# A change to a kernel

A Trainium2 kernel in Tile for eight cores. Each change is traced through the code before it is run; then its result is given, and at the end why.

## The inputs

From the reference program:

~~~python
D_MODEL = 2048
BATCH = 1
SEQ = 512
DEPTH = 1
GRID_W = 64
R_HEADS = 16
R_HEAD_DIM = 64
R_WIDTH = R_HEADS * R_HEAD_DIM
DECAY_LORA = 64
ICLR_LORA = 64
A_Q_HEADS = 16
A_KV_HEADS = 4
A_HEAD_DIM = 64
A_GROUP = A_Q_HEADS // A_KV_HEADS
A_WIDTH = A_Q_HEADS * A_HEAD_DIM
A_KV_WIDTH = A_KV_HEADS * A_HEAD_DIM
AXIS_DIM = A_HEAD_DIM // 2
Q_BLOCK = 128
ROPE_THETA = 10000.0
N_BRANCHES = 2
NORM_EPS = 1e-6
GN_EPS = 64e-5
SHIFT_SIZES = (R_WIDTH, R_WIDTH, R_WIDTH, 2 * DECAY_LORA, 2 * ICLR_LORA)
SHIFT_WIDTH = 3 * R_WIDTH + 2 * DECAY_LORA + 2 * ICLR_LORA
REST_SIZES = (R_WIDTH, A_WIDTH, A_KV_WIDTH, A_KV_WIDTH, A_WIDTH, N_BRANCHES * D_MODEL)
D_IN = SHIFT_WIDTH + 2 * R_WIDTH // 2 * 1 + 2 * A_WIDTH + 2 * A_KV_WIDTH + N_BRANCHES * D_MODEL - R_WIDTH + R_WIDTH // 1 * 0
kernel_name = "hybrid_rwkv7_axial_gqa_gated_block"
_first_inputs = setup_float32
_narrow_inputs = setup_float32
~~~

The reference program's inputs, by name, type and shape, before any split over the cores:

~~~text
x: bfloat16 [1, 512, 2048]
norm_g: bfloat16 [1, 2048]
w_in: bfloat16 [1, 2048, 11008]
shift_mu: bfloat16 [1, 2, 3328]
w0: bfloat16 [1, 2, 1024]
w_up: bfloat16 [1, 2, 64, 1024]
a0: bfloat16 [1, 2, 1024]
a_up: bfloat16 [1, 2, 64, 1024]
k_k: bfloat16 [1, 1024]
k_a: bfloat16 [1, 1024]
r_k: bfloat16 [1, 1024]
gn_w: bfloat16 [1, 1024]
gn_b: bfloat16 [1, 1024]
q_norm_g: bfloat16 [1, 64]
k_norm_g: bfloat16 [1, 64]
w_branch_rwkv: bfloat16 [1, 1024, 2048]
w_branch_attn: bfloat16 [1, 1024, 2048]
w_out: bfloat16 [1, 2048, 2048]
final_norm_g: bfloat16 [2048]
~~~

## The kernel

This version passes the check below. Parts that the changes do not touch are left out, as marked.

~~~python
from contextlib import ExitStack
import numpy as np
import ml_dtypes
import concourse.bass as bass
import concourse.tile as tile
from concourse import mybir
from concourse.masks import make_identity
BF = mybir.dt.bfloat16
F32 = mybir.dt.float32
ACT = mybir.ActivationFunctionType
ALU = mybir.AluOpType
AX = mybir.AxisListType
ALL = ("core_a", "core_b", "hbm")
GROUPS = [list(range(8))]
T, D, KT = 512, 2048, 16
NC4 = 12
KDEC = float(np.exp(-0.5))
def input_shard_spec():
    return {
        "w0": (None, None, ALL),
        "w_up": (None, None, None, ALL),
        "a0": (None, None, ALL),
# ... lines 23 to 32 left out
    }
def _constants():
    p = np.arange(128)
    ident = np.eye(128)
    blockones = (p[:, None] // 64 == p[None, :] // 64).astype(np.float64)
# ... lines 38 to 50 left out
        before = (q[:, None] < f[None, :]) if d == 0 else (q[:, None] > f[None, :])
        upto = before | (q[:, None] == f[None, :])
        after = (q[:, None] > f[None, :]) if d == 0 else (q[:, None] < f[None, :])
        masks += [-1.0 * before, 1.0 * upto, -1.0 * after]
    eye = (q[:, None] == f[None, :]).astype(np.float64)
# ... lines 56 to 59 left out
    pair = q // 2
    cs = np.concatenate([np.cos(ang)[:, pair].T, np.sin(ang)[:, pair].T], axis=1)
    return cb.astype(ml_dtypes.bfloat16), cs.astype(np.float32)
def kernel(tc, ins, outs):
    nc = tc.nc
    V, A, G, PE, SP = nc.vector, nc.scalar, nc.gpsimd, nc.tensor, nc.sync
    x, w_in, out = ins["x"], ins["w_in"], outs[0]
    pid = nc.partition_id()
    cb_np, cs_np = _constants()
    cb_d = nc.inline_tensor(cb_np, name="cbt")
    cs_d = nc.inline_tensor(cs_np, name="cst")
    stack = ExitStack()
    with stack:
        sb = stack.enter_context(tc.sbuf_pool(name="sb", bufs=1))
        mmp = stack.enter_context(tc.psum_pool(name="mm", bufs=2))
        axp = stack.enter_context(tc.psum_pool(name="aux", bufs=4))
        atp = stack.enter_context(tc.psum_pool(name="atp", bufs=2))
        def S(shape, name, dt=BF, tag=None, bufs=None):
            if tag is None:
                return sb.tile(shape, dt, name=name)
            return sb.tile(shape, dt, name=name, tag=tag, bufs=bufs)
        def aux(shape, dt=F32):
            return axp.tile(shape, dt, name="aux", tag="aux")
        def att(shape, dt=F32):
            return atp.tile(shape, dt, name="att", tag="att")
        A.preload_act_table_set("natural_log_exp_and_others")
        xt = [S([128, D], f"x{i}", tag="c4", bufs=NC4) for i in range(4)]
        prow_g = S([16, 128], "prow_g")
        prow = S([21, 128], "prow")
        mu = ins["shift_mu"]
        ident0 = S([128, 128], "ident0")
        make_identity(nc, ident0[:])
        with tc.manual_schedule(engines={mybir.EngineType.SP}):
            for i in range(4):
                SP.dma_start(out=xt[i][:], in_=x[0, i * 128:(i + 1) * 128, :])
                if i == 0:
                    SP.dma_start(out=prow_g[:], in_=ins["norm_g"][0, :].rearrange("(a p) -> a p", p=128))
        for i in range(2):
            m3 = mu[0, i, 0:3072].rearrange("(j r c) -> j r c", j=3, r=8)
            G.dma_start(out=prow[3 * i:3 * i + 3, :], in_=m3[:, bass.ds(pid, 1), :].rearrange("j r c -> j (r c)"))
            G.dma_start(out=prow[6 + 2 * i:8 + 2 * i, :], in_=mu[0, i, 3072:3328].rearrange("(j c) -> j c", j=2))
        G.dma_start(out=prow[10:12, :], in_=ins["w0"][0])
        G.dma_start(out=prow[12:14, :], in_=ins["a0"][0])
        for i, nm in enumerate(["k_k", "k_a", "r_k", "gn_w", "gn_b"]):
            G.dma_start(out=prow[14 + i:15 + i, :], in_=ins[nm][0:1, :])
        for j, nm in enumerate(["q_norm_g", "k_norm_g"]):
            for e in range(2):
                G.dma_start(out=prow[19 + j:20 + j, 64 * e:64 * e + 64], in_=ins[nm][0:1, :])
        junk = S([128, 1024], "junk", tag="c4", bufs=NC4)
        junk2 = S([128, 1024], "junk2", tag="c4", bufs=NC4)
        def loadw(name, parts, eng=SP):
            n = sum(c for _, c in parts)
            t = S([128, KT, n], name, tag="c4", bufs=NC4)
            o = 0
            for col, c in parts:
                eng.dma_start(out=t[:, :, o:o + c],
                              in_=w_in[0, :, bass.ds(col, c)].rearrange("(k p) c -> p k c", p=128))
                o += c
            return t
        def load2(name, rows, nk=KT):
            ts = []
            for i in range(nk // 8):
                t = S([128, 8, 256], f"{name}{i}", tag="c4", bufs=NC4)
                SP.dma_start(out=t[:], in_=rows[i * 1024:(i + 1) * 1024].rearrange("(k p) c -> p k c", p=128))
                ts.append(t)
            return ts
        w_lora = load2("w_lora", w_in[0, :, 3072:3328])
        w_k = loadw("w_k", [(pid * 128 + 1024, 128)])
        upw = S([128, 2, 128], "upw")
        SP.dma_start(out=upw[:, 0, :], in_=ins["w_up"][0].rearrange("d r c -> (d r) c"))
        SP.dma_start(out=upw[:, 1, :], in_=ins["a_up"][0].rearrange("d r c -> (d r) c"))
        w_r = loadw("w_r", [(pid * 128, 128)])
        cb = S([128, cb_np.shape[1]], "cb")
        SP.dma_start(out=cb[:], in_=cb_d[:, :])
        ident, blockones, center, perm = (cb[:, i * 128:(i + 1) * 128] for i in range(4))
# ... lines 135 to 138 left out
        eye = cb[:, m0 + 384: m0 + 448]
        w_v = loadw("w_v", [(pid * 128 + 2048, 128)])
        w_q = loadw("w_q", [(pid * 128 + 4352, 128)])
        kvh = pid // 2
        w_kv = loadw("w_kv", [(kvh * 64 + 5376, 64), (kvh * 64 + 5632, 64)])
        cs = S([128, 2 * T], "cs", F32, tag="PTc", bufs=1)
        SP.dma_start(out=cs[:], in_=cs_d[:, :])
        cosT, sinT = cs[:, 0:T], cs[:, T:2 * T]
        epsx = S([128, 1], "epsx", F32)
        V.memset(epsx[:], 1e-6)
        epsgn = S([128, 1], "epsgn", F32)
        V.memset(epsgn[:], 64e-5)
        ln220 = S([128, 1], "ln220", F32)
        V.memset(ln220[:], float(10.0 * np.log(2.0)))
        gT = S([128, 16], "gT", F32)
        pg = aux([128, 16], BF)
        PE.transpose(pg[:], prow_g[:], ident0[0:16, 0:16])
        V.tensor_copy(gT[:], pg[:])
        PADC = 2
        hT = S([128, KT, T + 2 * PADC], "hT", tag="hT", bufs=1)
        G.memset(hT[:, :, 0:PADC], 0.0)
        G.memset(hT[:, :, T + PADC:], 0.0)
        ssx = S([128, 4, 2], "ssx", F32)
        rsx = S([128, 4], "rsx", F32)
        for i in range(4):
            A.activation(junk[:], xt[i][:, 0:1024], ACT.Square, accum_out=ssx[:, i, 0:1])
            V.scalar_tensor_tensor(junk2[:], xt[i][:, 1024:2048], 1.0, xt[i][:, 1024:2048], ALU.mult, ALU.mult, accum_out=ssx[:, i, 1:2])
            V.tensor_tensor(rsx[:, i:i + 1], ssx[:, i, 0:1], ssx[:, i, 1:2], ALU.add)
            A.activation(rsx[:, i:i + 1], rsx[:, i:i + 1], ACT.Ln, scale=1.0 / D, bias=epsx[:])
            A.activation(rsx[:, i:i + 1], rsx[:, i:i + 1], ACT.Exp, scale=-0.5)
            V.tensor_scalar(xt[i][:], xt[i][:], rsx[:, i:i + 1], None, ALU.mult)
            lo = PADC + i * 128
            for g in range(2):
                pt = aux([128, 8, 128], BF)
                for k8 in range(8):
                    k = g * 8 + k8
                    PE.transpose(pt[:, k8, :], xt[i][:, k * 128:(k + 1) * 128], ident0[:])
                if g == 0:
                    V.tensor_tensor(hT[:, 0:8, lo:lo + 128], pt[:],
                                    gT[:, 0:8].unsqueeze(2).to_broadcast([128, 8, 128]), ALU.mult)
                else:
                    for k8 in range(8):
                        k = g * 8 + k8
                        A.activation(hT[:, k, lo:lo + 128], pt[:, k8, :], ACT.Copy, scale=gT[:, k:k + 1])
        def proj(ps, w, lo, n, c0_=0, cn=128):
            for k in range(KT):
                PE.matmul(ps, w[:, k, c0_:c0_ + cn] if not isinstance(w, list) else w[k // 8][:, k % 8, c0_:c0_ + cn], hT[:, k, PADC + lo:PADC + lo + n], start=(k == 0), stop=(k == KT - 1))
        def mmt():
            return mmp.tile([128, T], F32, name="mm", tag="mm")
        par = S([128, 21], "par", F32)
        pp = att([128, 22], BF)
        PE.transpose(pp[:, 0:21], prow[:], ident0[0:21, 0:21])
        V.tensor_copy(par[:], pp[:, 0:21])
        def pc(i):
            return par[:, i:i + 1]
        c0 = S([128, 5], "c0", F32)
        V.tensor_tensor(c0[:, 0:3], par[:, 0:3], par[:, 3:6], ALU.add)
        V.tensor_tensor(c0[:, 3:5], par[:, 6:8], par[:, 8:10], ALU.add)
        V.tensor_scalar(c0[:], c0[:], -1.0, 1.0, ALU.mult, ALU.add)
        half = S([128, 6], "half", F32)
        V.tensor_scalar(half[:, 0:4], par[:, 10:14], 0.5, None, ALU.mult)
        V.tensor_scalar(half[:, 4:5], pc(15), 0.5, None, ALU.mult)
        V.tensor_scalar(half[:, 5:6], pc(15), -0.5, 1.0, ALU.mult, ALU.add)
        qg8 = S([128, 1], "qg8", F32)
        V.tensor_scalar(qg8[:], pc(19), 0.125, None, ALU.mult)
        rkb = S([128, 128], "rkb")
        V.tensor_scalar(rkb[:], blockones, pc(16), None, ALU.mult)
        ps_l = aux([128, 2, 66])
        for j in range(2):
            for k in range(KT):
                PE.matmul(ps_l[:, j, :], w_lora[k // 8][:, k % 8, 128 * j:128 * j + 128], hT[:, k, bass.ds(pid * 64 + (PADC - 1), 66)],
                          start=(k == 0), stop=(k == KT - 1))
        lsh = S([128, 2, 64], "lsh", F32)
        lown = S([128, 2, 64], "lown")
        lps = S([128, 2, 66], "lps", F32)
        V.tensor_copy(lps[:], ps_l[:])
        for j in range(2):
            V.tensor_scalar(lsh[:, j, :], lps[:, j, 1:65], c0[:, 3 + j:4 + j], None, ALU.mult)
            V.scalar_tensor_tensor(lsh[:, j, :], lps[:, j, 0:64], pc(6 + j), lsh[:, j, :], ALU.mult, ALU.add)
            V.scalar_tensor_tensor(lsh[:, j, :], lps[:, j, 2:66], pc(8 + j), lsh[:, j, :], ALU.mult, ALU.add)
        A.activation(lown[:, 0, :], lsh[:, 0, :], ACT.Tanh)
        V.tensor_copy(lown[:, 1, :], lsh[:, 1, :])
        lall = S([128, 8, 128], "lall")
        oa_all = S([128, 8, T], "oa_all")
        PAT = "R p f -> S p R f"
        with tc.collective(replica_groups=GROUPS, shared_outs=[lall[:], oa_all[:]], sems=2) as cc1:
            cc1.remote_dma_broadcast_einops(lall[:], lown[:].rearrange("p j t -> p (j t)"), remote_sem=cc1.sems[0], repeat=PAT)
            cc1.wait_inc(cc1.sems[0], 16, acquire=[lall[:]])
        sh = [S([128, T], f"sh{j}", F32, tag="f2", bufs=9) for j in range(3)]
        shb = [S([128, T], f"shb{j}") for j in range(3)]
        for j, w in ((1, w_k), (0, w_r), (2, w_v)):
            ps = mmt()
            proj(ps[:], w, 0, T)
            A.activation(sh[j][:], ps[:], ACT.Copy, scale=c0[:, j:j + 1])
            V.scalar_tensor_tensor(sh[j][:, 1:T], ps[:, 0:T - 1], pc(j), sh[j][:, 1:T], ALU.mult, ALU.add)
            V.scalar_tensor_tensor(shb[j][:, 0:T - 1], ps[:, 1:T], pc(3 + j), sh[j][:, 0:T - 1], ALU.mult, ALU.add)
            V.tensor_copy(shb[j][:, T - 1:T], sh[j][:, T - 1:T])
        rb, kb, vb = shb
        ksqr = S([128, T], "ksqr", tag="b1", bufs=8)
        A.activation(ksqr[:], kb[:], ACT.Square, scale=pc(14))
        inv = [S([128, T], f"inv{i}", F32, tag="f2", bufs=9) for i in range(3)]
        pkk = aux([128, T])
        PE.matmul(pkk[:], blockones, ksqr[:], start=True, stop=True)
        V.tensor_scalar(inv[0][:], pkk[:], 1e-24, None, ALU.max)
        w_zr = loadw("w_zr", [(pid * 128 + 3328, 128)])
        w_za = loadw("w_za", [(pid * 128 + 5888, 128)])
        w_ga = load2("w_ga", w_in[0, :, bass.ds(pid * 256 + 8960, 256)])
        w_gr = load2("w_gr", w_in[0, :, bass.ds(pid * 256 + 6912, 256)])
        (wb_a,) = load2("wb_a", ins["w_branch_attn"][0], 8)
        (wb_r,) = load2("wb_r", ins["w_branch_rwkv"][0], 8)
        w_o = load2("w_o", ins["w_out"][0])
        xo = S([128, 4, 256], "xo")
        SP.dma_start(out=xo[:], in_=x[0, :, bass.ds(pid * 256, 256)].rearrange("(i p) c -> p i c", p=128))
        gf = S([128, 256], "gf")
        SP.dma_start(out=gf[:], in_=ins["final_norm_g"][:].unsqueeze(0).to_broadcast([128, 256]))
        smask = [S([128, T], f"smask{d}") for d in range(2)]
        for d in range(2):
            G.memset(smask[d][:], 1.0)
            edge = 0 if d == 0 else 63
            G.memset(smask[d][:].rearrange("p (n t) -> p n t", t=64)[:, :, edge:edge + 1], 0.0)
        ar, bt, kt_, E1, keff, lws, thas = [], [], [], [], [], [], []
        v3 = lambda t: t[:].rearrange("p (n t) -> p n t", t=64)
        for d in range(2):
            rows = slice(64 * d, 64 * d + 64)
            pw = aux([128, T])
            PE.matmul(pw[:].rearrange("p (r t) -> p r t", r=8), upw[rows, 0, :], lall[rows, :, 0:64], start=True, stop=True)
            lw = S([128, T], f"lw{d}", F32, tag="f2", bufs=9)
            A.activation(lw[:], pw[:], ACT.Tanh, scale=0.5, bias=half[:, d:d + 1])
            lws.append(lw)
        for d in range(2):
            rows = slice(64 * d, 64 * d + 64)
            pa = aux([128, T])
            PE.matmul(pa[:].rearrange("p (r t) -> p r t", r=8), upw[rows, 1, :], lall[rows, :, 64:128], start=True, stop=True)
            tha = S([128, T], f"tha{d}", tag="b1", bufs=8)
            last_tanh = A.activation(tha[:], pa[:], ACT.Tanh, scale=0.5, bias=half[:, 2 + d:3 + d])
            thas.append(tha)
        A.preload_act_table_set("natural_log_exp_and_others")
        A.activation(inv[0][:], inv[0][:], ACT.Ln, scale=float(2.0 ** 20))
        A.activation(inv[0][:], inv[0][:], ACT.Exp, scale=-0.5, bias=ln220[:])
        kkn = S([128, T], "kkn")
        V.scalar_tensor_tensor(kkn[:], kb[:], pc(14), inv[0][:], ALU.mult, ALU.mult)
        for d in range(2):
            lw, tha = lws[d], thas[d]
            V.tensor_scalar(lw[:], lw[:], -0.5 * KDEC, -0.5 * KDEC, ALU.mult, ALU.add)
            cum = S([128, T], f"cum{d}", F32, tag="f2", bufs=9)
            if d == 0:
                V.tensor_tensor_scan(cum[:], smask[0][:], lw[:], 0.0, ALU.mult, ALU.add)
            else:
                V.tensor_tensor_scan(cum[:, ::-1], smask[1][:, ::-1], lw[:, ::-1], 0.0, ALU.mult, ALU.add)
            e1 = S([128, 8, 65], f"e1{d}")
            o = 1 if d == 0 else 0
            G.memset(e1[:, :, 64 * d:64 * d + 1], 1.0)
            A.activation(e1[:, :, o:o + 64], v3(cum), ACT.Exp)
            e2 = S([128, T], f"e2{d}", tag="b1", bufs=8)
            A.activation(e2[:], cum[:], ACT.Exp, scale=-1.0)
            inc, exc = e1[:, :, o:o + 64], e1[:, :, 1 - o:65 - o]
            ar_d = S([128, 2, 8, 64], f"ar{d}")
            sg = S([128, T], f"sg{d}", tag="b1", bufs=8)
            V.tensor_scalar(sg[:], tha[:], 0.5, 0.5, ALU.mult, ALU.add)
            bt_d = S([128, T], f"bt{d}")
            V.tensor_tensor(sg[:], sg[:], kkn[:], ALU.mult)
            V.tensor_tensor(bt_d[:], sg[:], e2[:], ALU.mult)
            V.tensor_tensor(ar_d[:, 0], v3(kkn), exc, ALU.mult)
            V.tensor_tensor(ar_d[:, 1], v3(rb), inc, ALU.mult)
            ke = S([128, T], f"ke{d}")
            G.tensor_scalar(ke[:], tha[:], half[:, 4:5], half[:, 5:6], ALU.mult, ALU.add)
            G.tensor_tensor(ke[:], ke[:], kb[:], ALU.mult)
            kt_d = S([128, T], f"kt{d}")
            (V if d == 0 else G).tensor_tensor(kt_d[:], ke[:], e2[:], ALU.mult)
            ar.append(ar_d); bt.append(bt_d); kt_.append(kt_d); E1.append(e1); keff.append(ke)
        kes = S([128, T], "kes", tag="b1", bufs=8)
        G.tensor_tensor(kes[:], keff[0][:], keff[1][:], ALU.add)
        G.tensor_tensor(kes[:], kes[:], rb[:], ALU.mult)
        pcf = aux([128, T])
        PE.matmul(pcf[:], rkb[:], kes[:], start=True, stop=True)
        cvb = S([128, T], "cvb", F32)
        V.tensor_tensor(cvb[:], pcf[:], vb[:], ALU.mult)
        V.tensor_scalar(cvb[:], cvb[:], pc(18), None, ALU.add)
        vt = S([128, 4, 128], "vt")
        RH = [S([128, 2, 4, 2, 64], f"RH{d}") for d in range(2)]
        btt = [S([128, 4, 128], f"btt{d}") for d in range(2)]
        ktt = [S([128, 4, 128], f"ktt{d}") for d in range(2)]
        def tr4(srcs):
            p_ = aux([128, 4, 128], BF)
            for b in range(4):
                PE.transpose(p_[:, b, :], srcs(b), ident)
            return p_
        p_ = tr4(lambda b: vb[:, b * 128:(b + 1) * 128])
        A.copy(vt[:], p_[:])
        O_loc = S([128, 8, 64], "oloc", F32)
        Rp = [S([128, 8, 64], f"Rp{d}") for d in range(2)]
        PTm = [S([128, 8, 64], f"PTm{d}") for d in range(2)]
        Qh = [S([128, 8, 64], f"Qh{d}", F32) for d in range(2)]
        units = [(h, b, cp) for b in range(4) for cp in range(2) for h in range(2)]
        dunits = [(h, b, cp) for h in range(2) for b in range(4) for cp in range(2)]
        AM, KM, NM, XT = [], [], [], []
# ... lines 335 to 369 left out
        cur = []
# ... lines 371 to 375 left out
        for j in range(5):
            for d in range(2):
                Pc, PTc, Xc = cur[d]
                pP = aux([128, 2, 4, 64])
                for h, b, cp in dunits:
                    PE.matmul(pP[hs(cp), h, b, :], PTc[hs(cp), h, b, :], Pc[hs(cp), h, b, :], start=True, stop=True)
                Pn = S([128, 2, 4, 64], f"P{d}_{j}", tag=f"P{d}", bufs=2)
                A.copy(Pn[:], pP[:])
                PTn = None
                if j < 4:
                    pPT = aux([128, 2, 4, 64])
                    for h, b, cp in dunits:
                        PE.matmul(pPT[hs(cp), h, b, :], Pc[hs(cp), h, b, :], PTc[hs(cp), h, b, :], start=True, stop=True)
                    PTn_t = S([128, 2, 4, 64], f"PT{d}_{j}", tag=f"PT{d}", bufs=2)
                    (A.copy if d == 0 else V.tensor_copy)(PTn_t[:], pPT[:])
                    PTn = PTn_t[:]
                pX = aux([128, 2, 4, 64])
                for h, b, cp in dunits:
                    PE.matmul(pX[hs(cp), h, b, :], Pn[hs(cp), h, b, :], Xc[hs(cp), h, b, :], start=True, stop=True)
                Xn = S([128, 2, 4, 64], f"X{d}_{j + 1}", tag=f"X{d}", bufs=2)
                V.tensor_tensor(Xn[:], pX[:], Xc[:], ALU.add)
                cur[d] = (Pn[:], PTn, Xn)
        for d in range(2):
            pZ = aux([128, 2, 4, 64])
            for h, b, cp in dunits:
                PE.matmul(pZ[hs(cp), h, b, :], KM[d][hs(cp), h, b, 0, :], vt[hs(cp), b, hs(h)], start=True, stop=True)
            A.copy(RH[d][:, :, :, 1, :], pZ[:])
        Sst = [S([128, 8, 64], f"Sst{d}") for d in range(2)]
        for d in range(2):
            XTd = cur[d][2]
            WU = S([128, 2, 4, 2, 64], f"WU{d}")
            for h in range(2):
                pW = aux([128, 4, 2, 64])
                for b in range(4):
                    for cp in range(2):
                        PE.matmul(pW[hs(cp), b, :, :], XTd[hs(cp), h, b, :], RH[d][hs(cp), h, b, :, :], start=True, stop=True)
                if h == 0:
                    A.copy(WU[:, h], pW[:])
                else:
                    V.tensor_copy(WU[:, h], pW[:])
            pRP = [aux([128, 2, 4, 64]) for _ in range(2)]
            for b in range(4):
                for h in range(2):
                    for cp in range(2):
                        PE.matmul(pRP[cp][hs(h), 0, b, :], WU[hs(cp), h, b, 0, :], AM[d][hs(cp), h, b, 1, :], start=True, stop=True)
                        PE.matmul(pRP[cp][hs(h), 1, b, :], WU[hs(cp), h, b, 0, :], btt[d][hs(cp), b, hs(h)], start=True, stop=True)
            ar_v = ar[d][:, 1].rearrange("p (b c) t -> p b c t", c=2)
            Rp_v = Rp[d][:].rearrange("p (b c) t -> p b c t", c=2)
            PT_v = PTm[d][:].rearrange("p (b c) t -> p b c t", c=2)
            Qh_v = Qh[d][:].rearrange("p (b c) t -> p b c t", c=2)
            Ol_v = O_loc[:].rearrange("p (b c) t -> p b c t", c=2)
            dcol = 64 if d == 0 else 0
            Dc = E1[d][:, :, dcol:dcol + 1].rearrange("p (b c) o -> p b c o", c=2)
            for cp in range(2):
                V.tensor_tensor(PT_v[:, :, cp, :], eye.unsqueeze(1).to_broadcast([128, 4, 64]), pRP[cp][:, 1], ALU.subtract)
                V.tensor_tensor(Rp_v[:, :, cp, :], ar_v[:, :, cp, :], pRP[cp][:, 0], ALU.subtract)
            pQO = [aux([128, 2, 4, 64]) for _ in range(2)]
            for b in range(4):
                for h in range(2):
                    for cp in range(2):
                        U0 = WU[hs(cp), h, b, 1, :]
                        vv = vt[hs(cp), b, hs(h)]
                        PE.matmul(pQO[cp][hs(h), 0, b, :], btt[d][hs(cp), b, hs(h)], U0, start=True, stop=False)
                        PE.matmul(pQO[cp][hs(h), 0, b, :], ktt[d][hs(cp), b, hs(h)], vv, start=False, stop=True)
                        PE.matmul(pQO[cp][hs(h), 1, b, :], U0, AM[d][hs(cp), h, b, 1, :], start=True, stop=False)
                        PE.matmul(pQO[cp][hs(h), 1, b, :], vv, KM[d][hs(cp), h, b, 1, :], start=False, stop=True)
            for cp in range(2):
                V.tensor_tensor(Qh_v[:, :, cp, :], pQO[cp][:, 0], Dc[:, :, cp, :].to_broadcast([128, 4, 64]), ALU.mult)
                if d == 0:
                    A.copy(Ol_v[:, :, cp, :], pQO[cp][:, 1])
                else:
                    V.tensor_tensor(Ol_v[:, :, cp, :], pQO[cp][:, 1], Ol_v[:, :, cp, :], ALU.add)
            order = list(range(8)) if d == 0 else list(range(7, -1, -1))
            V.tensor_copy(Sst[d][:, order[1], :], Qh[d][:, order[0], :])
            for i in range(1, 7):
                n, nx = order[i], order[i + 1]
                pS = aux([128, 64])
                for h in range(2):
                    PE.matmul(pS[hs(h), :], PTm[d][hs(h), n, :], Sst[d][hs(h), n, :], start=True, stop=True)
                V.scalar_tensor_tensor(Sst[d][:, nx, :], pS[:], E1[d][:, n, dcol:dcol + 1], Qh[d][:, n, :], ALU.mult, ALU.add)
        ps_q = mmt()
        proj(ps_q[:], w_q, 0, T)
        qg = S([128, T], "qg", tag="b1", bufs=8)
        qsq = S([128, T], "qsq", tag="b1", bufs=8)
        A.activation(qsq[:], ps_q[:], ACT.Square)
        A.activation(qg[:], ps_q[:], ACT.Copy, scale=qg8[:])
        ps_kv = mmt()
        proj(ps_kv[:], w_kv, 0, T)
        kg = S([64, T], "kg", tag="b1", bufs=8)
        ksq = S([64, T], "ksq", tag="b1", bufs=8)
        va = S([128, T], "va")
        A.activation(ksq[:], ps_kv[0:64, :], ACT.Square)
        A.activation(kg[:], ps_kv[0:64, :], ACT.Copy, scale=par[0:64, 20:21])
        V.tensor_copy(va[64:128, :], ps_kv[64:128, :])
        for i, (lhs, sq) in ((1, (blockones, qsq)), (2, (ones64, ksq))):
            p_ = att([128, T])
            PE.matmul(p_[:], lhs, sq[:], start=True, stop=True)
            if i == 1:
                A.preload_act_table_set("natural_log_exp_and_others")
            A.activation(inv[i][:], p_[:], ACT.Ln, scale=1.0 / 64, bias=epsx[:])
            A.activation(inv[i][:], inv[i][:], ACT.Exp, scale=-0.5)
        rot = []
        for i, (lhs1, lhs2, src, nm) in enumerate(((None, perm, qg, "q"), (dup, dperm, kg, "k"))):
# ... lines 479 to 499 left out
        PT = S([128, 2, 4, T], "PT", tag="PTc", bufs=1)
        for qt in range(4):
            for e in range(2):
# ... lines 503 to 505 left out
                nm = sb.tile([128, 1], F32, name=f"nm{qt}{e}")
                V.tensor_reduce(nm[:], psc[:], AX.X, ALU.max, negate=True)
                pe_ = S([128, T], f"pe{qt}{e}", tag="pe", bufs=3)
                sm = sb.tile([128, 1], F32, name=f"sm{qt}{e}")
# ... lines 510 to 574 left out
        cc2 = stack.enter_context(cc2_cm)
        def gather2(i, dst, src):
            cc2.remote_dma_broadcast_einops(dst, src, remote_sem=cc2.sems[i], repeat=PAT)
            cc2.wait_inc(cc2.sems[i], 16, acquire=[dst])
        gather2(0, or_all[:], orr[:])
        for i in range(4):
# ... lines 581 to 616 left out
~~~

## The check

Each version is built for the chip and then run in the instruction-level simulator with its race detector on. The run must end, and the outputs must be finite and agree with the reference within bounds. A version can fail by a data race, a semaphore race, a deadlock, NaN or inf, wrong values, a read of memory that it has not written, or a refusal by the build. The simulator fills memory that was never written with NaN and refuses most reads of bytes that still belong to an earlier tile. Tile gives a tile its slot at its first write; tiles of one tag take their slots in the order in which the code first writes them, while other ready work may be reordered; a deadlock over slots is found when the kernel is built.

## Change 1, to the kernel above

~~~diff
--- before.py
+++ after.py
@@ -89,22 +89,29 @@
         mu = ins["shift_mu"]
         ident0 = S([128, 128], "ident0")
         make_identity(nc, ident0[:])
-        with tc.manual_schedule(engines={mybir.EngineType.SP}):
-            for i in range(4):
-                SP.dma_start(out=xt[i][:], in_=x[0, i * 128:(i + 1) * 128, :])
-                if i == 0:
-                    SP.dma_start(out=prow_g[:], in_=ins["norm_g"][0, :].rearrange("(a p) -> a p", p=128))
-        for i in range(2):
+        ET = mybir.EngineType
+        phase1 = ExitStack()
+        phase1.enter_context(tc.manual_schedule(engines={ET.SP, ET.PE, ET.Activation, ET.DVE}))
+        def ldx(i):
+            SP.dma_start(out=xt[i][:], in_=x[0, i * 128:(i + 1) * 128, :])
+        def ldmu(i):
             m3 = mu[0, i, 0:3072].rearrange("(j r c) -> j r c", j=3, r=8)
-            G.dma_start(out=prow[3 * i:3 * i + 3, :], in_=m3[:, bass.ds(pid, 1), :].rearrange("j r c -> j (r c)"))
-            G.dma_start(out=prow[6 + 2 * i:8 + 2 * i, :], in_=mu[0, i, 3072:3328].rearrange("(j c) -> j c", j=2))
-        G.dma_start(out=prow[10:12, :], in_=ins["w0"][0])
-        G.dma_start(out=prow[12:14, :], in_=ins["a0"][0])
+            SP.dma_start(out=prow[3 * i:3 * i + 3, :], in_=m3[:, bass.ds(pid, 1), :].rearrange("j r c -> j (r c)"))
+            SP.dma_start(out=prow[6 + 2 * i:8 + 2 * i, :], in_=mu[0, i, 3072:3328].rearrange("(j c) -> j c", j=2))
+        ldx(0)
+        SP.dma_start(out=prow_g[:], in_=ins["norm_g"][0, :].rearrange("(a p) -> a p", p=128))
+        ldx(1)
+        ldmu(0)
+        ldx(2)
+        ldmu(1)
+        ldx(3)
+        SP.dma_start(out=prow[10:12, :], in_=ins["w0"][0])
+        SP.dma_start(out=prow[12:14, :], in_=ins["a0"][0])
         for i, nm in enumerate(["k_k", "k_a", "r_k", "gn_w", "gn_b"]):
-            G.dma_start(out=prow[14 + i:15 + i, :], in_=ins[nm][0:1, :])
+            SP.dma_start(out=prow[14 + i:15 + i, :], in_=ins[nm][0:1, :])
         for j, nm in enumerate(["q_norm_g", "k_norm_g"]):
-            for e in range(2):
-                G.dma_start(out=prow[19 + j:20 + j, 64 * e:64 * e + 64], in_=ins[nm][0:1, :])
+            SP.dma_start(out=prow[19 + j:20 + j, :].rearrange("o (e c) -> o e c", e=2),
+                         in_=ins[nm][0:1, :].unsqueeze(1).to_broadcast([1, 2, 64]))
         junk = S([128, 1024], "junk", tag="c4", bufs=NC4)
         junk2 = S([128, 1024], "junk2", tag="c4", bufs=NC4)
         def loadw(name, parts, eng=SP):
@@ -160,26 +167,34 @@
         G.memset(hT[:, :, T + PADC:], 0.0)
         ssx = S([128, 4, 2], "ssx", F32)
         rsx = S([128, 4], "rsx", F32)
-        for i in range(4):
+        dg = S([128, 4, 128], "dg")
+        def stats(i):
             A.activation(junk[:], xt[i][:, 0:1024], ACT.Square, accum_out=ssx[:, i, 0:1])
             V.scalar_tensor_tensor(junk2[:], xt[i][:, 1024:2048], 1.0, xt[i][:, 1024:2048], ALU.mult, ALU.mult, accum_out=ssx[:, i, 1:2])
             V.tensor_tensor(rsx[:, i:i + 1], ssx[:, i, 0:1], ssx[:, i, 1:2], ALU.add)
             A.activation(rsx[:, i:i + 1], rsx[:, i:i + 1], ACT.Ln, scale=1.0 / D, bias=epsx[:])
             A.activation(rsx[:, i:i + 1], rsx[:, i:i + 1], ACT.Exp, scale=-0.5)
-            V.tensor_scalar(xt[i][:], xt[i][:], rsx[:, i:i + 1], None, ALU.mult)
+            V.tensor_scalar(dg[:, i, :], ident0[:], rsx[:, i:i + 1], None, ALU.mult)
+        stats(0)
+        for i in range(4):
             lo = PADC + i * 128
-            for g in range(2):
-                pt = aux([128, 8, 128], BF)
-                for k8 in range(8):
-                    k = g * 8 + k8
-                    PE.transpose(pt[:, k8, :], xt[i][:, k * 128:(k + 1) * 128], ident0[:])
-                if g == 0:
-                    V.tensor_tensor(hT[:, 0:8, lo:lo + 128], pt[:],
-                                    gT[:, 0:8].unsqueeze(2).to_broadcast([128, 8, 128]), ALU.mult)
-                else:
-                    for k8 in range(8):
-                        k = g * 8 + k8
-                        A.activation(hT[:, k, lo:lo + 128], pt[:, k8, :], ACT.Copy, scale=gT[:, k:k + 1])
+            pts = []
+            for g in range(4):
+                pt = aux([128, 4, 128])
+                pts.append(pt)
+                for k4 in range(4):
+                    k = g * 4 + k4
+                    PE.matmul(pt[:, k4, :], xt[i][:, k * 128:(k + 1) * 128], dg[:, i, :], start=True, stop=True)
+            if i < 3:
+                stats(i + 1)
+            for g in range(4):
+                nv = (4, 4, 2, 0)[g]
+                if nv:
+                    V.tensor_tensor(hT[:, g * 4:g * 4 + nv, lo:lo + 128], pts[g][:, 0:nv, :],
+                                    gT[:, g * 4:g * 4 + nv].unsqueeze(2).to_broadcast([128, nv, 128]), ALU.mult)
+                for k4 in range(nv, 4):
+                    k = g * 4 + k4
+                    A.activation(hT[:, k, lo:lo + 128], pts[g][:, k4, :], ACT.Copy, scale=gT[:, k:k + 1])
         def proj(ps, w, lo, n, c0_=0, cn=128):
             for k in range(KT):
                 PE.matmul(ps, w[:, k, c0_:c0_ + cn] if not isinstance(w, list) else w[k // 8][:, k % 8, c0_:c0_ + cn], hT[:, k, PADC + lo:PADC + lo + n], start=(k == 0), stop=(k == KT - 1))
@@ -201,8 +216,6 @@
         V.tensor_scalar(half[:, 5:6], pc(15), -0.5, 1.0, ALU.mult, ALU.add)
         qg8 = S([128, 1], "qg8", F32)
         V.tensor_scalar(qg8[:], pc(19), 0.125, None, ALU.mult)
-        rkb = S([128, 128], "rkb")
-        V.tensor_scalar(rkb[:], blockones, pc(16), None, ALU.mult)
         ps_l = aux([128, 2, 66])
         for j in range(2):
             for k in range(KT):
@@ -210,36 +223,109 @@
                           start=(k == 0), stop=(k == KT - 1))
         lsh = S([128, 2, 64], "lsh", F32)
         lown = S([128, 2, 64], "lown")
-        lps = S([128, 2, 66], "lps", F32)
-        V.tensor_copy(lps[:], ps_l[:])
         for j in range(2):
-            V.tensor_scalar(lsh[:, j, :], lps[:, j, 1:65], c0[:, 3 + j:4 + j], None, ALU.mult)
-            V.scalar_tensor_tensor(lsh[:, j, :], lps[:, j, 0:64], pc(6 + j), lsh[:, j, :], ALU.mult, ALU.add)
-            V.scalar_tensor_tensor(lsh[:, j, :], lps[:, j, 2:66], pc(8 + j), lsh[:, j, :], ALU.mult, ALU.add)
+            A.activation(lsh[:, j, :], ps_l[:, j, 1:65], ACT.Copy, scale=c0[:, 3 + j:4 + j])
+            V.scalar_tensor_tensor(lsh[:, j, :], ps_l[:, j, 0:64], pc(6 + j), lsh[:, j, :], ALU.mult, ALU.add)
+            dst = lsh if j == 0 else lown
+            V.scalar_tensor_tensor(dst[:, j, :], ps_l[:, j, 2:66], pc(8 + j), lsh[:, j, :], ALU.mult, ALU.add)
         A.activation(lown[:, 0, :], lsh[:, 0, :], ACT.Tanh)
-        V.tensor_copy(lown[:, 1, :], lsh[:, 1, :])
         lall = S([128, 8, 128], "lall")
         oa_all = S([128, 8, T], "oa_all")
         PAT = "R p f -> S p R f"
         with tc.collective(replica_groups=GROUPS, shared_outs=[lall[:], oa_all[:]], sems=2) as cc1:
             cc1.remote_dma_broadcast_einops(lall[:], lown[:].rearrange("p j t -> p (j t)"), remote_sem=cc1.sems[0], repeat=PAT)
             cc1.wait_inc(cc1.sems[0], 16, acquire=[lall[:]])
+        smask = [S([128, T], f"smask{d}") for d in range(2)]
+        for d in range(2):
+            G.memset(smask[d][:], 1.0)
+            edge = 0 if d == 0 else 63
+            G.memset(smask[d][:].rearrange("p (n t) -> p n t", t=64)[:, :, edge:edge + 1], 0.0)
         sh = [S([128, T], f"sh{j}", F32, tag="f2", bufs=9) for j in range(3)]
         shb = [S([128, T], f"shb{j}") for j in range(3)]
-        for j, w in ((1, w_k), (0, w_r), (2, w_v)):
-            ps = mmt()
-            proj(ps[:], w, 0, T)
+        rb, kb, vb = shb
+        v3 = lambda t: t[:].rearrange("p (n t) -> p n t", t=64)
+        def shift(j, ps):
             A.activation(sh[j][:], ps[:], ACT.Copy, scale=c0[:, j:j + 1])
             V.scalar_tensor_tensor(sh[j][:, 1:T], ps[:, 0:T - 1], pc(j), sh[j][:, 1:T], ALU.mult, ALU.add)
             V.scalar_tensor_tensor(shb[j][:, 0:T - 1], ps[:, 1:T], pc(3 + j), sh[j][:, 0:T - 1], ALU.mult, ALU.add)
             V.tensor_copy(shb[j][:, T - 1:T], sh[j][:, T - 1:T])
-        rb, kb, vb = shb
+        lws, thas, cums, E1, e2s, ar, bt, kt_, keff = [], [], [], [], [], [], [], [], []
+        ps_k = mmt()
+        proj(ps_k[:], w_k, 0, T)
+        ps_r = mmt()
+        proj(ps_r[:, 0:256], w_r, 0, 256)
+        pws, pas = [], []
+        for d in range(2):
+            rows = slice(64 * d, 64 * d + 64)
+            pw = aux([128, T])
+            PE.matmul(pw[:].rearrange("p (r t) -> p r t", r=8), upw[rows, 0, :], lall[rows, :, 0:64], start=True, stop=True)
+            pws.append(pw)
+        for d in range(2):
+            rows = slice(64 * d, 64 * d + 64)
+            pa = aux([128, T])
+            PE.matmul(pa[:].rearrange("p (r t) -> p r t", r=8), upw[rows, 1, :], lall[rows, :, 64:128], start=True, stop=True)
+            pas.append(pa)
+        shift(1, ps_k)
+        for d in range(2):
+            lw = S([128, T], f"lw{d}", F32, tag="f2", bufs=9)
+            A.activation(lw[:], pws[d][:], ACT.Tanh, scale=0.5, bias=half[:, d:d + 1])
+            lws.append(lw)
         ksqr = S([128, T], "ksqr", tag="b1", bufs=8)
         A.activation(ksqr[:], kb[:], ACT.Square, scale=pc(14))
+        for d in range(2):
+            tha = S([128, T], f"tha{d}", tag="b1", bufs=8)
+            A.activation(tha[:], pas[d][:], ACT.Tanh, scale=0.5, bias=half[:, 2 + d:3 + d])
+            thas.append(tha)
         inv = [S([128, T], f"inv{i}", F32, tag="f2", bufs=9) for i in range(3)]
         pkk = aux([128, T])
         PE.matmul(pkk[:], blockones, ksqr[:], start=True, stop=True)
-        V.tensor_scalar(inv[0][:], pkk[:], 1e-24, None, ALU.max)
+        proj(ps_r[:, 256:512], w_r, 256, 256)
+        for d in range(2):
+            V.tensor_scalar(lws[d][:], lws[d][:], -0.5 * KDEC, -0.5 * KDEC, ALU.mult, ALU.add)
+            cum = S([128, T], f"cum{d}", F32, tag="f2", bufs=9)
+            if d == 0:
+                V.tensor_tensor_scan(cum[:], smask[0][:], lws[d][:], 0.0, ALU.mult, ALU.add)
+                V.tensor_scalar(inv[0][:], pkk[:], 1e-24, None, ALU.max)
+            else:
+                V.tensor_tensor_scan(cum[:, ::-1], smask[1][:, ::-1], lws[d][:, ::-1], 0.0, ALU.mult, ALU.add)
+            cums.append(cum)
+            e1 = S([128, 8, 65], f"e1{d}")
+            G.memset(e1[:, :, 64 * d:64 * d + 1], 1.0)
+            E1.append(e1)
+            e2s.append(S([128, T], f"e2{d}", tag="b1", bufs=8))
+        A.preload_act_table_set("natural_log_exp_and_others")
+        A.activation(inv[0][:], inv[0][:], ACT.Ln, scale=float(2.0 ** 20))
+        A.activation(inv[0][:], inv[0][:], ACT.Exp, scale=-0.5, bias=ln220[:])
+        kkn = S([128, T], "kkn")
+        V.scalar_tensor_tensor(kkn[:], kb[:], pc(14), inv[0][:], ALU.mult, ALU.mult)
+        for d in range(2):
+            o = 1 - d
+            A.activation(E1[d][:, :, o:o + 64], v3(cums[d]), ACT.Exp)
+            A.activation(e2s[d][:], cums[d][:], ACT.Exp, scale=-1.0)
+        ps_v = mmt()
+        proj(ps_v[:], w_v, 0, T)
+        for d in range(2):
+            o = 1 - d
+            tha, e1, e2 = thas[d], E1[d], e2s[d]
+            inc, exc = e1[:, :, o:o + 64], e1[:, :, 1 - o:65 - o]
+            ar_d = S([128, 2, 8, 64], f"ar{d}")
+            sg = S([128, T], f"sg{d}", tag="b1", bufs=8)
+            V.tensor_scalar(sg[:], tha[:], 0.5, 0.5, ALU.mult, ALU.add)
+            bt_d = S([128, T], f"bt{d}")
+            V.tensor_tensor(sg[:], sg[:], kkn[:], ALU.mult)
+            V.tensor_tensor(bt_d[:], sg[:], e2[:], ALU.mult)
+            V.tensor_tensor(ar_d[:, 0], v3(kkn), exc, ALU.mult)
+            if d == 0:
+                shift(0, ps_r)
+            V.tensor_tensor(ar_d[:, 1], v3(rb), inc, ALU.mult)
+            ke = S([128, T], f"ke{d}")
+            G.tensor_scalar(ke[:], tha[:], half[:, 4:5], half[:, 5:6], ALU.mult, ALU.add)
+            G.tensor_tensor(ke[:], ke[:], kb[:], ALU.mult)
+            kt_d = S([128, T], f"kt{d}")
+            (V if d == 0 else G).tensor_tensor(kt_d[:], ke[:], e2[:], ALU.mult)
+            ar.append(ar_d); bt.append(bt_d); kt_.append(kt_d); keff.append(ke)
+        shift(2, ps_v)
+        phase1.close()
         w_zr = loadw("w_zr", [(pid * 128 + 3328, 128)])
         w_za = loadw("w_za", [(pid * 128 + 5888, 128)])
         w_ga = load2("w_ga", w_in[0, :, bass.ds(pid * 256 + 8960, 256)])
@@ -251,64 +337,11 @@
         SP.dma_start(out=xo[:], in_=x[0, :, bass.ds(pid * 256, 256)].rearrange("(i p) c -> p i c", p=128))
         gf = S([128, 256], "gf")
         SP.dma_start(out=gf[:], in_=ins["final_norm_g"][:].unsqueeze(0).to_broadcast([128, 256]))
-        smask = [S([128, T], f"smask{d}") for d in range(2)]
-        for d in range(2):
-            G.memset(smask[d][:], 1.0)
-            edge = 0 if d == 0 else 63
-            G.memset(smask[d][:].rearrange("p (n t) -> p n t", t=64)[:, :, edge:edge + 1], 0.0)
-        ar, bt, kt_, E1, keff, lws, thas = [], [], [], [], [], [], []
-        v3 = lambda t: t[:].rearrange("p (n t) -> p n t", t=64)
-        for d in range(2):
-            rows = slice(64 * d, 64 * d + 64)
-            pw = aux([128, T])
-            PE.matmul(pw[:].rearrange("p (r t) -> p r t", r=8), upw[rows, 0, :], lall[rows, :, 0:64], start=True, stop=True)
-            lw = S([128, T], f"lw{d}", F32, tag="f2", bufs=9)
-            A.activation(lw[:], pw[:], ACT.Tanh, scale=0.5, bias=half[:, d:d + 1])
-            lws.append(lw)
-        for d in range(2):
-            rows = slice(64 * d, 64 * d + 64)
-            pa = aux([128, T])
-            PE.matmul(pa[:].rearrange("p (r t) -> p r t", r=8), upw[rows, 1, :], lall[rows, :, 64:128], start=True, stop=True)
-            tha = S([128, T], f"tha{d}", tag="b1", bufs=8)
-            last_tanh = A.activation(tha[:], pa[:], ACT.Tanh, scale=0.5, bias=half[:, 2 + d:3 + d])
-            thas.append(tha)
-        A.preload_act_table_set("natural_log_exp_and_others")
-        A.activation(inv[0][:], inv[0][:], ACT.Ln, scale=float(2.0 ** 20))
-        A.activation(inv[0][:], inv[0][:], ACT.Exp, scale=-0.5, bias=ln220[:])
-        kkn = S([128, T], "kkn")
-        V.scalar_tensor_tensor(kkn[:], kb[:], pc(14), inv[0][:], ALU.mult, ALU.mult)
-        for d in range(2):
-            lw, tha = lws[d], thas[d]
-            V.tensor_scalar(lw[:], lw[:], -0.5 * KDEC, -0.5 * KDEC, ALU.mult, ALU.add)
-            cum = S([128, T], f"cum{d}", F32, tag="f2", bufs=9)
-            if d == 0:
-                V.tensor_tensor_scan(cum[:], smask[0][:], lw[:], 0.0, ALU.mult, ALU.add)
-            else:
-                V.tensor_tensor_scan(cum[:, ::-1], smask[1][:, ::-1], lw[:, ::-1], 0.0, ALU.mult, ALU.add)
-            e1 = S([128, 8, 65], f"e1{d}")
-            o = 1 if d == 0 else 0
-            G.memset(e1[:, :, 64 * d:64 * d + 1], 1.0)
-            A.activation(e1[:, :, o:o + 64], v3(cum), ACT.Exp)
-            e2 = S([128, T], f"e2{d}", tag="b1", bufs=8)
-            A.activation(e2[:], cum[:], ACT.Exp, scale=-1.0)
-            inc, exc = e1[:, :, o:o + 64], e1[:, :, 1 - o:65 - o]
-            ar_d = S([128, 2, 8, 64], f"ar{d}")
-            sg = S([128, T], f"sg{d}", tag="b1", bufs=8)
-            V.tensor_scalar(sg[:], tha[:], 0.5, 0.5, ALU.mult, ALU.add)
-            bt_d = S([128, T], f"bt{d}")
-            V.tensor_tensor(sg[:], sg[:], kkn[:], ALU.mult)
-            V.tensor_tensor(bt_d[:], sg[:], e2[:], ALU.mult)
-            V.tensor_tensor(ar_d[:, 0], v3(kkn), exc, ALU.mult)
-            V.tensor_tensor(ar_d[:, 1], v3(rb), inc, ALU.mult)
-            ke = S([128, T], f"ke{d}")
-            G.tensor_scalar(ke[:], tha[:], half[:, 4:5], half[:, 5:6], ALU.mult, ALU.add)
-            G.tensor_tensor(ke[:], ke[:], kb[:], ALU.mult)
-            kt_d = S([128, T], f"kt{d}")
-            (V if d == 0 else G).tensor_tensor(kt_d[:], ke[:], e2[:], ALU.mult)
-            ar.append(ar_d); bt.append(bt_d); kt_.append(kt_d); E1.append(e1); keff.append(ke)
         kes = S([128, T], "kes", tag="b1", bufs=8)
         G.tensor_tensor(kes[:], keff[0][:], keff[1][:], ALU.add)
         G.tensor_tensor(kes[:], kes[:], rb[:], ALU.mult)
+        rkb = S([128, 128], "rkb")
+        G.tensor_scalar(rkb[:], blockones, pc(16), None, ALU.mult)
         pcf = aux([128, T])
         PE.matmul(pcf[:], rkb[:], kes[:], start=True, stop=True)
         cvb = S([128, T], "cvb", F32)
@@ -401,9 +434,9 @@
                 PE.matmul(pZ[hs(cp), h, b, :], KM[d][hs(cp), h, b, 0, :], vt[hs(cp), b, hs(h)], start=True, stop=True)
             A.copy(RH[d][:, :, :, 1, :], pZ[:])
         Sst = [S([128, 8, 64], f"Sst{d}") for d in range(2)]
-        for d in range(2):
-            XTd = cur[d][2]
-            WU = S([128, 2, 4, 2, 64], f"WU{d}")
+        WUs = [S([128, 2, 4, 2, 64], f"WU{d}") for d in range(2)]
+        for d in range(2):
+            XTd, WU = cur[d][2], WUs[d]
             for h in range(2):
                 pW = aux([128, 4, 2, 64])
                 for b in range(4):
@@ -413,22 +446,25 @@
                     A.copy(WU[:, h], pW[:])
                 else:
                     V.tensor_copy(WU[:, h], pW[:])
+        pair = lambda t: t.rearrange("p (b c) t -> p b c t", c=2)
+        Dcs = []
+        for d in range(2):
+            WU = WUs[d]
             pRP = [aux([128, 2, 4, 64]) for _ in range(2)]
             for b in range(4):
                 for h in range(2):
                     for cp in range(2):
                         PE.matmul(pRP[cp][hs(h), 0, b, :], WU[hs(cp), h, b, 0, :], AM[d][hs(cp), h, b, 1, :], start=True, stop=True)
                         PE.matmul(pRP[cp][hs(h), 1, b, :], WU[hs(cp), h, b, 0, :], btt[d][hs(cp), b, hs(h)], start=True, stop=True)
-            ar_v = ar[d][:, 1].rearrange("p (b c) t -> p b c t", c=2)
-            Rp_v = Rp[d][:].rearrange("p (b c) t -> p b c t", c=2)
-            PT_v = PTm[d][:].rearrange("p (b c) t -> p b c t", c=2)
-            Qh_v = Qh[d][:].rearrange("p (b c) t -> p b c t", c=2)
-            Ol_v = O_loc[:].rearrange("p (b c) t -> p b c t", c=2)
             dcol = 64 if d == 0 else 0
-            Dc = E1[d][:, :, dcol:dcol + 1].rearrange("p (b c) o -> p b c o", c=2)
+            Dcs.append(pair(E1[d][:, :, dcol:dcol + 1]))
             for cp in range(2):
-                V.tensor_tensor(PT_v[:, :, cp, :], eye.unsqueeze(1).to_broadcast([128, 4, 64]), pRP[cp][:, 1], ALU.subtract)
-                V.tensor_tensor(Rp_v[:, :, cp, :], ar_v[:, :, cp, :], pRP[cp][:, 0], ALU.subtract)
+                V.tensor_tensor(pair(PTm[d][:])[:, :, cp, :], eye.unsqueeze(1).to_broadcast([128, 4, 64]), pRP[cp][:, 1], ALU.subtract)
+                V.tensor_tensor(pair(Rp[d][:])[:, :, cp, :], pair(ar[d][:, 1])[:, :, cp, :], pRP[cp][:, 0], ALU.subtract)
+        orders = [list(range(8)), list(range(7, -1, -1))]
+        Ol_v = pair(O_loc[:])
+        for d in range(2):
+            WU = WUs[d]
             pQO = [aux([128, 2, 4, 64]) for _ in range(2)]
             for b in range(4):
                 for h in range(2):
@@ -440,15 +476,16 @@
                         PE.matmul(pQO[cp][hs(h), 1, b, :], U0, AM[d][hs(cp), h, b, 1, :], start=True, stop=False)
                         PE.matmul(pQO[cp][hs(h), 1, b, :], vv, KM[d][hs(cp), h, b, 1, :], start=False, stop=True)
             for cp in range(2):
-                V.tensor_tensor(Qh_v[:, :, cp, :], pQO[cp][:, 0], Dc[:, :, cp, :].to_broadcast([128, 4, 64]), ALU.mult)
+                V.tensor_tensor(pair(Qh[d][:])[:, :, cp, :], pQO[cp][:, 0], Dcs[d][:, :, cp, :].to_broadcast([128, 4, 64]), ALU.mult)
                 if d == 0:
                     A.copy(Ol_v[:, :, cp, :], pQO[cp][:, 1])
                 else:
                     V.tensor_tensor(Ol_v[:, :, cp, :], pQO[cp][:, 1], Ol_v[:, :, cp, :], ALU.add)
-            order = list(range(8)) if d == 0 else list(range(7, -1, -1))
-            V.tensor_copy(Sst[d][:, order[1], :], Qh[d][:, order[0], :])
-            for i in range(1, 7):
-                n, nx = order[i], order[i + 1]
+            V.tensor_copy(Sst[d][:, orders[d][1], :], Qh[d][:, orders[d][0], :])
+        for i in range(1, 7):
+            for d in range(2):
+                n, nx = orders[d][i], orders[d][i + 1]
+                dcol = 64 if d == 0 else 0
                 pS = aux([128, 64])
                 for h in range(2):
                     PE.matmul(pS[hs(h), :], PTm[d][hs(h), n, :], Sst[d][hs(h), n, :], start=True, stop=True)
~~~

### Trace

1. The diff hunk by hunk.
 - Loads: `phase1` opens `manual_schedule` for SP, PE, Activation and DVE. The `prow` loads move from G to SP, and the two half-row loads become one broadcast load.
 - Norm: `dg` is new. Transposes become matmuls into four fp32 `aux` tiles per `i`, and `stats(i + 1)` runs ahead.
 - `rkb` moves to G after `kes`. `lps` goes, so `ps_l` is read directly.
 - Projections, tanh, scan and exp are reordered. `ps_r` is filled in two halves, `smask` moves up, and `phase1.close()` follows `shift(2, ps_v)`.
 - The old copy of that block is removed.
 - The WU, RP, QO and state loops are split by stage. `Dcs`, `orders` and `pair` are new.

2. Loads. `prow` rows 0-2, 6-7, 3-5, 8-9, 10-11, 12-13, 14-18, 19 and 20 make 21 rows, so none stays unwritten. The last two use a destination viewed as [1, 2, 64] and a source with step 0 over `e`. The Trainium skill's DMA page forbids naming a destination element twice but lets a source repeat; here only the source repeats. `pid` already serves SP in `loadw`.

3. Tag c4 has 12 slots. Can the fixed order choke it? The tiles are `xt` 4, `w_lora` 2, `w_k`, `w_r`, `w_v`, `w_q`, `w_kv`, `junk`, `junk2`: 13. The passing code has the same 13, in the same textual order, and the same need: `junk2` must be written before `xt[0]` can be released. It builds, so `junk2` there has a slot before the thirteenth claim, and the tile left to wait must be a load such as `w_kv`. In the new code such a waiting `w_kv` load blocks SP. Only `cs` follows it on SP before the later weights, and `cs` is first needed in the rotary part. The i = 0 matmuls that free `xt[0]` need `ident0`, `dg` and x, none of them behind `w_kv`. The SP queue also has more loads ahead of `w_kv` than before. No cycle follows from that, but how the fixed orders of four engines meet slot claims is the one point the print does not settle fully.

4. The diagonal matmul. `PE.matmul(pt[:, k4, :], xt[i][...], dg[:, i, :])` gives out[c, t] = x[t, c] · rs[t], the scaled transpose. `pt` is 4·128·4 = 2048 bytes, one bank. Each `start=True` clears bits over the bank, but every column block has only one matmul, so nothing that must still accumulate is lost. Rounding `rs` to bf16 is an error of about 0.2-0.4 percent per token, where the old code rounded each product.

5. `aux` slots, four. i = 0: `pg` holds one, freed by `V.tensor_copy(gT[:], pg[:])`, which stands before `stats(0)` on DVE. `pts[3]` can then use it. i = 1 needs `pts[0]` of i = 0, freed by the first V multiply, which stands after `stats(1)` on DVE; `stats(1)` waits for `xt[1]` and ACT only. `dg[:, 1, :]` comes from `stats(1)` as well. i = 3 skips stats and runs the same way. Evacuation: g = 0 and 1 all V, g = 2 two blocks V and two ACT, g = 3 all ACT, so 16 blocks are written.

6. V and ACT both read `pts[2]`. A PSUM collision? The skill's PSUM page says even two reads of one bank and quadrant by two engines collide. The accesses are tracked per bank between engines and serialised in code order, which agrees with each engine's fixed order, so the added edges cannot form a cycle.

7. `ps_l` read directly. ACT copies columns 1:65 scaled; V adds columns 0:64, then 2:66 into `lsh` (j = 0) or `lown` (j = 1). Each V instruction has one PSUM tensor input, the allowed count. `lown[:, 0, :]` comes from the Tanh, `lown[:, 1, :]` from V, and both precede the broadcast.

8. PE order against the collective: `proj` k, half of r, `pw` 0 and 1, `pa` 0 and 1, `pkk`, the other half of r, v. `pw` waits for `lall`, which needs `lown`, which needs `ps_l`, all earlier. The wait is still `wait_inc(cc1.sems[0], 16, ...)`, unmoved. `aux`: `ps_l` is read out before `lown`, so `pw0`, `pw1`, `pa0`, `pa1` fit. `pkk` needs `pw0` freed by `lw0` on ACT. ACT order is `sh1`, `lw0`, `lw1`, `ksqr`, `tha0`, `tha1`; `ksqr` needs `kb` from `shift(1)`, first on DVE. `pkk` then runs, and neither ACT nor DVE waits for it earlier in its queue.

9. Does the split of `ps_r` lose the first half? Columns 0:256 finish with k = 15 before the second `start=True`. That flag clears the bits of the bank, not data, as the PSUM page states, and no later matmul adds to 0:256. The rhs is `hT` 258:514 for the second half. `shift(0, ps_r)` reads after both.

10. `mm` has two slots: `ps_k`, `ps_r`, `ps_v`. `ps_v` takes the slot of `ps_k`, whose readers are in `shift(1)`. `ps_q` later takes the slot of `ps_r`, read by `shift(0)`.

11. DVE and ACT over the rest. DVE: `lw0` scaled, scan 0, max of `pkk`, `lw1`, scan 1, `kkn`. ACT: Ln, Exp on `inv[0]`, then the four exps on `cums`. `kkn` waits for Exp, and Exp for the max, earlier on DVE. In d = 0 V reaches `shift(0)`, whose ACT copy stands after the exps. `kt_d` for d = 0 waits for `ke` on G, which needs `tha` and `kb`. All edges point backward in the code. `E1`: d = 0 has column 0 set and 1:65 by Exp; d = 1 has column 64 set and 0:64 by Exp. All 65 columns are written.

12. Tags. f2 (9) in first-write order: `sh1`, `lw0`, `lw1`, `cum0`, `inv0`, `cum1`, `sh0`, `sh2`, then `inv1`; `inv2` is the tenth and takes the slot of `sh1`, long finished. b1 (8): `ksqr`, `tha0`, `tha1`, `e20`, `e21`, `sg0`, `sg1`, `kes`; `qg` is ninth and takes `ksqr`. Space: `dg` adds 1024 bytes and `lps` frees 528, a small growth.

13. `rkb` on G multiplies SBUF `blockones` by a pointer scalar in SBUF; no PSUM operand is on G. It is written before `pcf` reads it.

14. Split loops. `WUs[d]` is filled for both d before `pRP`. `pRP` takes two `aux` slots per d, freed by V. `pQO` d = 0 writes `O_loc` through ACT before V adds for d = 1. State, i = 1: d = 0 uses chunk 1 to 2, d = 1 chunk 6 to 5; i = 6: 6 to 7 and 1 to 0. `Sst` chunk 1 (d = 0) and 6 (d = 1) are seeded from `Qh` before the loop. `dcol` is set inside it for each d.

15. Removed names: `last_tanh`, `Dc`, `order`, `Qh_v` and others have no printed later use. The lines left out cannot be checked for them.

16. Weighing. No printed line shows a certain fault. The riskiest new access is the c4 slot claim under four fixed queues (step 3), with `aux` next; `V.tensor_copy(gT[:], pg[:])` and the V-first evacuations close `aux`, and `cs` being the only load queued behind `w_kv` eases c4. The forecast is a pass, with a slot deadlock at build as the main alternative.

Verdict before the run: it passes the check (chance of passing: 72 in 100).

### Result

The version deadlocked.

~~~text
concourse.bass_interp.DeadlockException: Deadlock detected!
Tile junk2_146 (needed by I-186, InstTensorScalarPtr from kernel.py::173) is waiting for a slot of tag 'c4' of pool 'sb' (bufs=12); all of that tag's slots are held by junk_145, w_k_151, w_kv_164, w_lora0_147, w_lora1_149, w_q_162, w_r_156, w_v_160, x0_114, x1_115, x2_116, x3_117.
If the tiles on a line above must be live at the same time, raise bufs= for their tag or give some of them another tag.
Core 0, ins I-187, InstTensorTensor from kernel.py::174 deadlocked waiting for instruction I-186, InstTensorScalarPtr from kernel.py::173 to complete in instruction I-187
Core 0, ins I-188, InstActivation from kernel.py::175 deadlocked waiting for instruction I-187, InstTensorTensor from kernel.py::174 to complete in instruction I-188
Core 0, ins I-189, InstActivation from kernel.py::176 deadlocked waiting for instruction I-188, InstActivation from kernel.py::175 to complete in instruction I-189
Core 0, ins I-190, InstTensorScalarPtr from kernel.py::177 deadlocked waiting for instruction I-189, InstActivation from kernel.py::176 to complete in instruction I-190
Core 0, ins I-190, InstTensorScalarPtr from kernel.py::177 deadlocked waiting for instruction I-187, InstTensorTensor from kernel.py::174 to start in instruction I-190
Core 0, ins I-192, InstMatmult from kernel.py::187 deadlocked waiting for instruction I-190, InstTensorScalarPtr from kernel.py::177 to complete in instruction I-192
Core 0, ins I-193, InstMatmult from kernel.py::187 deadlocked waiting for instruction I-190, InstTensorScalarPtr from kernel.py::177 to complete in instruction I-193
Core 0, ins I-193, InstMatmult from kernel.py::187 deadlocked waiting for instruction I-192, InstMatmult from kernel.py::187 to start in instruction I-193
Core 0, ins I-194, InstMatmult from kernel.py::187 deadlock
~~~

## Trying a fix

The message says `junk2`, first written by I-186 in `stats(0)` at line 173, waits for a c4 slot, while `junk`, `w_k`, `w_kv`, `w_lora0`, `w_lora1`, `w_q`, `w_r`, `w_v` and `x0` to `x3` hold all 12. The code has 4 + 2 + 5 + 2 = 13 such tiles before any is released. With SP and DVE both in the fixed order of `phase1`, the weight loads, `w_kv` included, claim their slots before `junk2`. `dg` then waits through I-187 to I-190, so the matmuls from I-192 on never finish reading `x0`; the listing is cut at I-194. Step 3 counted 13 but took `w_kv` for the waiting tile. A repair must supply room for the thirteenth. Both scratch tiles are 2048 bytes against a slot of at least 4096 bytes, so one slot can hold both, with no load moved and no SBUF added.

~~~diff
--- before.py
+++ after.py
@@ -113,6 +113,6 @@
             SP.dma_start(out=prow[19 + j:20 + j, :].rearrange("o (e c) -> o e c", e=2),
                          in_=ins[nm][0:1, :].unsqueeze(1).to_broadcast([1, 2, 64]))
-        junk = S([128, 1024], "junk", tag="c4", bufs=NC4)
-        junk2 = S([128, 1024], "junk2", tag="c4", bufs=NC4)
+        junks = S([128, 2048], "junks", tag="c4", bufs=NC4)
+        junk, junk2 = junks[:, 0:1024], junks[:, 1024:2048]
         def loadw(name, parts, eng=SP):
             n = sum(c for _, c in parts)
~~~

Twelve tiles now meet twelve slots, so `stats(0)` can write both scratch halves, `dg` follows and the x tiles are released. The later weights need ten slots, and the x tiles, the scratch tile, `w_lora`, `w_k`, `w_r` and `w_v` free ten. ACT and DVE write disjoint columns. The risks left are a second deadlock or a value error in the reordered part that this stop hid, and a left-out use of the scratch names; a pass is likelier. Chance of passing: 80 in 100.

The patched version passed the check.

The patched version passed, so twelve claims fit and no second fault of the reordered part shows; it was not run on a chip. The patch cures the fault, adds no order between the two scratch writers and keeps the change whole. It gives up the separate release of each scratch tile, since one slot now waits for the last use of both halves. The paragraph before the patch ties the claims to the fixed order of SP and DVE. The weight loads claim before `junk2` because the code writes them first, and this held in the passing kernel as well. Moving the `w_kv` load below the norm loop is another place, untested.

## Why change 1 failed

The section on the check gives the rule: a slot is taken at the first write, in code order within a tag, so `junk2` is the thirteenth claim on c4.

The thirteen tiles were in the passing kernel too. There ACT was not fixed, so likely all four Squares, which read only `xt[i]`, ran ahead and `junk` gave up its slot. Under `phase1`, the Square of `stats(1)` stands behind the Ln and Exp of `stats(0)`, which wait for `junk2`.

On a chip. The build stops while the instructions are being ordered, so no program exists and nothing reaches a chip.

The trace in hindsight. Step 3 went wrong. It counted 13 tiles correctly, then said "the tile left to wait must be a load such as `w_kv`". That was inferred from the earlier build passing, not from the order of first writes. Its sentence "It builds, so `junk2` there has a slot before the thirteenth claim" is false for the same reason. What had made the old build pass, likely the freedom of ACT, was not looked for, although the diff names `ET.Activation` in `manual_schedule`.

Step 3 itself noted that `junk2` must be written before `xt[0]` can be released, yet when it listed what the i = 0 matmuls need it did not follow `dg` back through `rsx` and `ssx` to that write, so its "none of them behind `w_kv`" is wrong. Step 5 took `stats(0)` for granted and did not ask for the slot that its V instruction needs.

Step 16's remark that `cs` being the only load behind `w_kv` eases c4 rests on the wrong waiting tile, and its "No printed line shows a certain fault" is false, since the order of first writes and the fixed ACT queue are both printed. Step 12 has a slip without effect here: of the printed b1 tiles the ninth by first write is `qsq`, whose Square stands before the copy into `qg`. The pass of the patched version agrees with the trace in showing no second fault.

To carry over. When a change fixes an engine's order, list each tag's tiles by first write; if they exceed `bufs`, find a holder that can be released for the extra tile, and check that its last accesses do not wait for that tile, either through data or by standing behind a dependent of it on a fixed engine.
